# A change to a kernel

A Trainium2 kernel in Tile. Each change is traced through the code before it is run; then its result is given, and at the end why.

## The inputs

From the reference program:

~~~python
D_MODEL = 1024
BATCH = 1
SEQ = 1024
DEPTH = 1
DEC_BATCH = 1
DEC_SEQ = 1024
PAST_LEN = 128
N_META = 16
GRID_W = 64
HEAD_DIM = 64
N_Q_HEADS = 8
N_KV_HEADS = 2
ATTN_WIDTH = N_Q_HEADS * HEAD_DIM
KV_WIDTH = N_KV_HEADS * HEAD_DIM
LRU_WIDTH = D_MODEL - ATTN_WIDTH
LRU_BLOCKS = 8
LRU_BLOCK_W = LRU_WIDTH // LRU_BLOCKS
IN_WIDTH = ATTN_WIDTH + 2 * KV_WIDTH + 2 * LRU_WIDTH
CONV_W = 4
CONV_LEFT = 2
LRU_C = 8.0
ROPE_AXIS_DIM = HEAD_DIM // 2
ROPE_THETA = 10000.0
Q_BLOCK = 128
FFN_HIDDEN = -(-8 * D_MODEL // (3 * 256)) * 256
EPS = 1e-6
kernel_name = "hymba_griffin_axial_gqa_encoder"
_drawn_inputs = setup_inputs
def setup_inputs(seed: int = 0) -> dict:
    key = jax.random.key(seed)
    ks = jax.random.split(key, 24)
    f32 = jnp.float32
    nrm = lambda k, shape, scale: scale * jax.random.normal(k, shape, f32)
    gain = lambda k, shape: 1.0 + 0.02 * jax.random.normal(k, shape, f32)
    u = jax.random.uniform(ks[14], (DEPTH, 2, LRU_WIDTH), f32, minval=0.9, maxval=0.999)
    s = u ** (1.0 / LRU_C)
    lru_lam = jnp.log(s) - jnp.log1p(-s)
    return {
        "x_prompt": jax.random.normal(ks[0], (BATCH, SEQ, D_MODEL), f32),
        "x_sample": jax.random.normal(ks[1], (DEC_BATCH, DEC_SEQ, D_MODEL), f32),
        "meta_tokens": nrm(ks[2], (N_META, D_MODEL), 1.0),
        "norm_mix_g": gain(ks[3], (DEPTH, D_MODEL)),
        "w_in": nrm(ks[4], (DEPTH, D_MODEL, IN_WIDTH), D_MODEL ** -0.5),
        "q_norm_g": gain(ks[5], (DEPTH, HEAD_DIM)),
        "k_norm_g": gain(ks[6], (DEPTH, HEAD_DIM)),
        "conv_w": nrm(ks[7], (DEPTH, CONV_W, LRU_WIDTH), CONV_W ** -0.5),
        "conv_b": nrm(ks[8], (DEPTH, LRU_WIDTH), 0.01),
        "lru_w_a": nrm(ks[9], (DEPTH, 2, LRU_BLOCKS, LRU_BLOCK_W, LRU_BLOCK_W), LRU_BLOCK_W ** -0.5),
        "lru_b_a": nrm(ks[10], (DEPTH, 2, LRU_WIDTH), 0.01),
        "lru_w_x": nrm(ks[11], (DEPTH, 2, LRU_BLOCKS, LRU_BLOCK_W, LRU_BLOCK_W), LRU_BLOCK_W ** -0.5),
        "lru_b_x": nrm(ks[12], (DEPTH, 2, LRU_WIDTH), 0.01),
        "lru_lam": lru_lam,
        "attn_out_g": gain(ks[15], (DEPTH, ATTN_WIDTH)),
        "lru_out_g": gain(ks[16], (DEPTH, LRU_WIDTH)),
        "w_out": nrm(ks[17], (DEPTH, D_MODEL, D_MODEL), D_MODEL ** -0.5),
        "norm_ffn_g": gain(ks[18], (DEPTH, D_MODEL)),
        "w_gate_up": nrm(ks[19], (DEPTH, D_MODEL, 2 * FFN_HIDDEN), D_MODEL ** -0.5),
        "w_down": nrm(ks[20], (DEPTH, FFN_HIDDEN, D_MODEL), FFN_HIDDEN ** -0.5),
        "final_norm_g": gain(ks[21], (D_MODEL,)),
    }
def setup_inputs(seed=0):
    import zlib
    import numpy as np
    out = dict(_drawn_inputs(seed))
    spreads = {}
    factors = {'q_norm_g': 4.66,
     'k_norm_g': 4.675,
     'lru_b_a': 21.95,
     'lru_b_x': 8.0,
     'attn_out_g': 14.993,
     'lru_out_g': 15.025,
     'norm_ffn_g': 5.18,
     'final_norm_g': 7.489}
    for name, (base, spread) in spreads.items():
        noise = np.random.default_rng([zlib.crc32(name.encode()), seed]).standard_normal(out[name].shape)
        drawn = base * np.exp(spread * noise) if base else spread * noise
        out[name] = __import__('jax').numpy.asarray(drawn.astype(out[name].dtype))
    for name, factor in factors.items():
        out[name] = (out[name] * factor).astype(out[name].dtype)
    return out
~~~

## The kernel

This version passes the check below. Parts that the changes do not touch are left out, as marked.

~~~python
from contextlib import ExitStack
import concourse.bass as bass
import concourse.tile as tile
from concourse import mybir
from concourse._compat import with_exitstack
from concourse.masks import make_identity
F32 = mybir.dt.float32
F32R = mybir.dt.float32r
AF = mybir.ActivationFunctionType
ALU = mybir.AluOpType
AX = mybir.AxisListType
PSUM = bass.MemoryType.PSUM
P = 128
D = 1024
KD = D // P
NT = 1024
TT = NT // P
NM = 16
L = NT + NM
HD = 64
NH = 8
NKV = 2
LW = 512
CT = LW // P
# ... lines 25 to 39 left out
class Engine:
# ... lines 41 to 48 left out
    def __init__(self, eng, kind, plan):
        self.eng, self.kind, self.plan, self.free, self.sqrt = eng, kind, plan, 0.0, False
        self.cold, self.win, self.busy = True, 0, 0.0
    def clock(self, start, cost):
        while start >= (self.win + 1) * self.WINDOW:
# ... lines 54 to 59 left out
    def __getattr__(self, op):
        fn = getattr(self.eng, op)
        def emit(*args, **kw):
            plan = self.plan
# ... lines 64 to 68 left out
            ins = [a for a in aps if not any(a is o for o in aps[:1])]
            start = plan.ready(ins, outs)
            if op == "dma_start":
                start = max(start, plan.now, plan.dma)
                plan.dma = start + cols(out) * out.shape[0] * 4 / 340e3 + 0.1
                end = plan.end
                plan.done(ins, outs, plan.dma + 1.8)
                plan.end = end
                return fn(*args, **kw)
            if self.kind == "pe" and plan.depth == 0:
                plan.pace(max(start, self.free))
                start = plan.ready(ins, outs)
# ... lines 81 to 93 left out
            else:
                self.free = max(self.free, start, plan.now)
            self.free += cost
            plan.done(ins, outs, self.free + self.SYNC)
            if self.kind == "pe":
                plan.now = max(plan.now, self.free)
            return fn(*args, **kw)
        return emit
class Plan:
    LEAD = 0.3
    def __init__(self):
        self.now = self.end = self.dma = 0.0
        self.depth = 0
        self.tasks = []
        self.tiles = {}
        self.slots = {}
        self.last = {}
        self.bufs = {"rope_sm": 1, "_sm_": 4, "_ps_g_": 5, "_ps_d_": 3}
    @staticmethod
    def key(ap):
        dims = list(ap.ap)
        lo = ap.offset % dims[0][0] if dims[0][0] else ap.offset
        hi = lo + 1
        for st, n in dims[1:]:
            if st > 0:
                hi += st * (n - 1)
            else:
                lo += st * (n - 1)
        p0 = ap.offset // dims[0][0] if dims[0][0] else 0
        st, n = dims[1] if len(dims) > 2 else (0, 1)
        w = hi - lo - st * (n - 1)
        if not (w < st and n > 1):
            st, n, w = 0, 1, hi - lo
        return ap.tensor, (lo, hi, p0, p0 + dims[0][1], st, n, w)
# ... lines 128 to 135 left out
    def slot_free(self, tile):
        names = self.slots.get(tile.cap_key, ())
        n = next((n for tag, n in self.bufs.items() if tag in str(tile.cap_key)), 1)
        return self.last[names[-n]] if len(names) >= n else 0.0
    def ready(self, ins, outs):
        t = 0.0
        for aps, k in ((ins, 0), (outs, 1)):
            for ap in aps:
# ... lines 144 to 147 left out
                if d is None:
# ... lines 149 to 155 left out
    def done(self, ins, outs, end):
        self.end = max(self.end, end)
        for aps, k in ((ins, 1), (outs, 0)):
            for ap in aps:
# ... lines 160 to 162 left out
                if tile.name not in self.tiles:
                    self.slots.setdefault(tile.cap_key, []).append(tile.name)
# ... lines 165 to 167 left out
    def pace(self, start):
        while True:
            t = min((e[0] for e in self.tasks), default=1e9)
            if t > start:
                break
            self.now = max(self.now, t)
            self.tick()
    def spawn(self, g, wait=0.0):
        self.tasks.append([self.now + wait, g])
        return g
    def tick(self, us=0.0):
        self.now += us
        for e in list(self.tasks):
            if e[0] <= self.now + 1e-6:
                end, self.end = self.end, 0.0
                self.depth += 1
                try:
                    wait = next(e[1])
                    e[0] = max(self.now + 0.05, self.end - self.LEAD) if wait is None else self.now + wait
                except StopIteration:
                    self.tasks.remove(e)
                self.depth -= 1
# ... lines 190 to 199 stand in the diff
        while self.tasks:
            self.finish(*[e[1] for e in self.tasks])
@with_exitstack
def hymba_kernel(ctx, tc, ins, outs, dbg=None):
    nc = tc.nc
    plan = Plan()
    pe, act, dve, pool = (Engine(e, k, plan) for e, k in (
        (nc.tensor, "pe"), (nc.scalar, "act"), (nc.vector, "dve"), (nc.gpsimd, "pool")))
    sync = Engine(nc.sync, "sync", plan)
    spawn, tick, live, wait_for, finish, drain = (
        plan.spawn, plan.tick, plan.live, plan.wait_for, plan.finish, plan.drain)
    sb = ctx.enter_context(tc.tile_pool(name="sb", bufs=1))
    ctx.enter_context(tc.manual_schedule())
    def slot(tag, shape, dt=F32, name=None):
        return sb.tile(shape, dt, tag=tag, name=name or tag)
    def fv(ap):
        return ap.bitcast(F32)
    def dump(name, ap):
        if dbg is not None and name in dbg:
# ... lines 219 to 221 left out
    ones2 = sb.tile([P, 2], F32, name="ones2")
    dve.memset(ones2, 1.0)
    onec = ones2[:, 0:1]
    negh = sb.tile([P, TT], F32, name="negh")
    dve.memset(negh, -0.5)
    sm = ctx.enter_context(tc.tile_pool(name="sm", bufs=4))
    ropeC = {n: sb.tile([P, TT, HD], F32, name="ropeC" + n) for n in "qk"}
    ropeS = {n: sb.tile([P, TT, HD], F32, name="ropeS" + n) for n in "qk"}
    gk_b = sb.tile([P, HD], F32, name="gk_b")
    meta_lru = sb.tile([P, CT, NM], F32, name="meta_lru")
    convw = sb.tile([P, CT, 4], F32, name="convw")
    convb = sb.tile([P, CT], F32, name="convb")
    hb_a = sb.tile([P, 2, CT], F32, name="hb_a")
    hb_x = sb.tile([P, 2, CT], F32, name="hb_x")
    c2 = sb.tile([P, 2, CT], F32, name="c2")
    c2n = sb.tile([P, 2, CT], F32, name="c2n")
    c2d = sb.tile([P, 2, CT], F32, name="c2d")
    g_att = sb.tile([P, CT], F32, name="g_att")
    g_lru = sb.tile([P, CT], F32, name="g_lru")
# ... lines 241 to 244 left out
    def setup_rope(T_, arena):
# ... lines 246 to 251 left out
        rs = arena2[:, 512:1024].rearrange("p (t d) -> p t d", d=HD)
        sync.dma_start(out=rc, in_=ins["rope"][0].rearrange("(t p) d -> p t d", p=P))
        sync.dma_start(out=rs, in_=ins["rope"][1].rearrange("(t p) d -> p t d", p=P))
        yield 8.0
        for nm, g, scale in (("k", gk_b, 1.0), ("q", gq_b, 0.125)):
# ... lines 257 to 261 left out
            pool.tensor_tensor(ropeC[nm], rc, gs[:, None, :].to_broadcast([P, TT, HD]), ALU.mult)
            yield
            gv = gs.rearrange("p (a b c) -> p a b c", a=2, b=2)
            for a in range(2):
                for b in range(2):
                    c0 = a * 32 + b * 16
                    pool.tensor_tensor(
                        ropeS[nm][:, :, c0:c0 + 16],
                        rs[:, :, c0:c0 + 16],
                        gv[:, a, 1 - b, :][:, None, :].to_broadcast([P, TT, 16]),
# ... lines 272 to 274 left out
    def setup_lru(arena):
        with nc.allow_non_contiguous_dma(reason="small per-channel parameters"):
# ... lines 277 to 279 left out
            sync.dma_start(out=g_att, in_=ins["attn_out_g"][0].rearrange("(c p) -> p c", p=P))
# ... lines 281 to 289 left out
        ab, e, t, t2, acc, mx = (w(i) for i in range(6))
        dve.scalar_tensor_tensor(ab, lam, -1.0, lam, ALU.mult, ALU.max)
        act.activation(e, ab, AF.Exp, scale=-1.0)
        dve.tensor_scalar(t, e, 2.0, None, ALU.add)
        dve.reciprocal(t, t)
        dve.tensor_tensor(t, t, e, ALU.mult)
        dve.tensor_tensor(t2, t, t, ALU.mult)
        dve.memset(acc, 1.0 / 19.0)
        for k in range(8, -1, -1):
            dve.tensor_tensor(acc, acc, t2, ALU.mult)
            dve.tensor_scalar(acc, acc, 1.0 / (2 * k + 1), None, ALU.add)
# ... lines 301 to 303 left out
        dve.scalar_tensor_tensor(acc, acc, 2.0, mx, ALU.mult, ALU.add)
# ... lines 305 to 307 left out
    def rstd(src_ss, n, width, cols=1):
        ms = sm.tile([P, cols], F32, tag=f"ms{cols}", name="ms")
        pool.tensor_scalar(ms[:n], src_ss, 1.0 / width, EPS, ALU.mult, ALU.add)
        r = sm.tile([P, cols], F32, tag=f"rs{cols}", name="rs")
        pool.tensor_tensor(r[:n], ms[:n], negh[:n, :cols], ALU.pow)
        return r
    class WStream:
        def __init__(self, items, lo_eng, hi_dve=False):
# ... lines 316 to 319 left out
            self.raw = {}
            self.out = {}
            self.lo_eng = lo_eng
        def load(self):
# ... lines 324 to 327 left out
            raw = slot(f"wr{i % 2}", [P, 4, 256], name="wraw")
            for dst, src in self.items[i]:
                sync.dma_start(out=raw[:, :, dst], in_=src)
            self.raw[i] = raw
        def split(self, hi=None, lo=None):
# ... lines 333 to 336 left out
            raw = self.raw.pop(i)
            hi = slot(f"wh{i % 2}", [P, 4, 256], F32R, name="whi") if hi is None else hi
            lo = slot(f"wl{i % 2}", [P, 4, 256], F32R, name="wlo") if lo is None else lo
            if self.hi_dve and 4 <= i < 10:
                dve.tensor_copy(hi, raw)
            else:
                act.copy(hi, raw)
            self.lo_eng(i).tensor_tensor(lo, raw, fv(hi), ALU.subtract)
            self.out[i] = (hi, lo)
        def prime(self, n_split=1):
            self.load()
            self.load()
            for _ in range(n_split):
                self.split()
        def take(self, i, ahead=True):
            if ahead:
                while self.n_split < min(i + 2, len(self.items)):
                    self.split()
                    self.load()
            return self.out.pop(i)
    def wcols(w, kh, c0, n):
        return w[kh * 512:(kh + 1) * 512, c0:c0 + n].rearrange("(k p) c -> p k c", p=P)
    def mm3(out, lh, ll, rh, rl, first, last):
        pe.matmul(out, lhsT=lh, rhs=rh, start=first, stop=False)
        pe.matmul(out, lhsT=lh, rhs=rl, start=False, stop=False)
        pe.matmul(out, lhsT=ll, rhs=rh, start=False, stop=last)
    def chain(*gs):
        for g in gs:
            yield from g
    S_Q = [f"s{i}" for i in range(4)]
    S_Z = [f"s{i}" for i in range(4, 8)]
    S_K, S_C, S_CH, S_CL, S_XIN, S_GW, S_GR = (f"s{i}" for i in range(10, 17))
    w_in = ins["w_in"][0]
    w_out = ins["w_out"][0]
    def norm_task(src, dst, g_b, n):
        ss = sm.tile([P, 1], F32, tag="ss", name="ss")
        act.activation(dst[:n], src[:n], AF.Square, accum_out=ss[:n])
# ... lines 374 to 377 left out
    def trans_half(mk, xn, xs, c0, n, hf):
# ... lines 379 to 382 left out
        hi, lo = xs[hf][:, :, c0:c0 + n], xs[2 + hf][:, :, c0:c0 + n]
# ... lines 384 to 388 left out
        T.x = ins["x"][b]
        kv = [[(slice(0, 256), wcols(w_in, kh, 512, 256))] for kh in range(2)]
        items = []
        for ct in range(CT):
# ... lines 393 to 398 left out
        for c0 in (0, 256):
            for kh in range(2):
                items.append([(slice(0, 256), wcols(w_in, kh, c0, 256))])
        T.ws = WStream(items, lambda i: pool if i >= (4 if b else 2) else dve, True)
        T.xa, T.xb = (("XH0", "XL0"), ("XH1", "XL1"))[::1 if b == 0 else -1]
        T.xs = [None] * 4
        T.g = sm.tile([P, D], F32, tag="rope", name="gmix", bufs=1)
        T.xt = {}
        T.xn = {}
# ... lines 408 to 412 left out
        T.xt[t] = slot(XT_TAGS[t % 4], [P, D], name="xt")
        sync.dma_start(out=T.xt[t], in_=T.x[t * P:(t + 1) * P, :])
    def xnorm(T, t):
        T.xn[t] = slot(XN_TAGS[t % 4], [P, D], name="xn")
# ... lines 417 to 447 left out
    def p1(T, b):
        T.st = ExitStack()
        ps = T.ps = T.st.enter_context(tc.tile_pool(name="ps", bufs=1, space=PSUM))
        st = ExitStack()
        ps_a = st.enter_context(tc.tile_pool(name="ps_a", bufs=1, space=PSUM))
        T.tset, T.ti = (0, 1, 2), 0
        def bank(tag, shape, name):
            return (ps_a if tag[0] == "a" else ps).tile(shape, F32, tag=tag, name=name)
# ... lines 456 to 464 left out
        T.bank, T.bank_t = bank, bank_t
# ... lines 466 to 543 left out
        def kv_meta_post(kp):
# ... lines 545 to 548 left out
            tmp = slot(S_Q[3], [P, 512], name="ropem")[:NM, 0:256]
# ... lines 550 to 569 left out
        def q_mm(qc, wbase, order, ready):
            banks = []
            for kh in range(2):
                wh, wl = ws.take(wbase + kh)
                for t in range(TT):
# ... lines 575 to 580 left out
                    if t % 2 == 1 and kh == 1:
                        if not qtok:
                            wait_for(lambda: CT - 1 in live_g)
# ... lines 584 to 643 left out
        def conv_task(ct):
            xin, cs = xins[ct % 2], css[ct % 2]
# ... lines 646 to 653 left out
        def lru_task(ct):
# ... lines 655 to 665 left out
            cs = css[ct % 2]
# ... lines 667 to 698 left out
            mul = pool if ct < CT - 1 else dve
# ... lines 700 to 732 left out
        T.n_g = T.n_mm = T.n_kv = 0
        class LruMM:
# ... lines 735 to 739 left out
            def piece(self, ai, kh, evac=True):
                ct, lin = self.ct, ai < NPIN
                c0, c1 = self.cols(ai)
# ... lines 743 to 755 left out
            def evac(self, ai):
                ct, lin, o = self.ct, ai < NPIN, self.o[ai]
                c0, c1 = self.cols(ai)
# ... lines 759 to 761 left out
                if lin:
# ... lines 763 to 769 left out
                    if c1 == L:
                        lru_tasks.append(spawn(lru_task(ct)))
                else:
                    if ct not in z:
                        finish(*r0_tasks)
                        z[ct] = slot(S_Z[ct], [P, NT], name=f"z{ct}")
                    live_z.setdefault(ct, []).append(spawn(gelu_task(ct, o, c0 - NM)))
# ... lines 777 to 779 left out
            def rest(self, pins=range(NPIN)):
                for ais in (pins, range(NPIN, NPIN + 2)):
                    for kh in range(2):
                        for ai in ais:
                            self.piece(ai, kh)
                        if kh == 0 and ais is not pins:
# ... lines 786 to 791 left out
        def xm_task():
            xm = slot(S_C, [P, D], name="xm")
# ... lines 794 to 797 left out
            for hf in range(2):
                trans_half(bank_t, xmn, xs, 0, NM, hf)
        def split_task(bufs):
            for hi, lo in bufs:
                ws.split(hi, lo)
                ws.load()
                yield
        def kv_mm(t, tag, w, tmp):
            kp = bank(tag, [P, 1, 256], "qp0")
            for hf in range(2):
                tok_half(kp[:, 0], NM + t * P, P, *w[hf], hf, hf == 0, hf == 1)
                tick()
                yield
            r_tasks.append(spawn(kv_post(kp, t, 1, lambda n: (tmp[:, 0], tmp[:, 1]), [])))
        if b == 0:
            for hf in range(2):
                xs_alloc(T, hf)
            wx = slot("H", [P, 4, 4, 256], F32R, name="wx")
            xmn = slot(S_GR, [P, D], name="xmn")
            second = (wx[:, 0], wx[:, 1]), (wx[:, 2], wx[:, 3])
            xm = spawn(xm_task(), 9.0)
            early = spawn(split_task(second), 12.0)
            setup = slot(S_Z[3], [P, 1024], name="setup")
            rp, lr = spawn(setup_rope(T, setup)), spawn(setup_lru(setup), 20.0)
            nx = T.nx
            for t in range(TT + 1):
                if t + 2 < TT:
                    nx.append(spawn(xnorm(T, t + 2)))
                if t < TT:
                    finish(nx[t])
# ... lines 828 to 831 left out
                kv = kv_mm(t - 1, ("a2", "d0", "d1")[t % 3], first, ktmp[:, (t - 1) % 4]) if t else iter(())
                for hf in range(2):
                    if t < TT:
                        trans_half(bank_t, T.xn[t], xs, NM + t * P, P, hf)
                    tick()
                    next(kv, None)
                next(kv, None)
                if t == 4:
                    finish(early, xm)
# ... lines 841 to 847 left out
            mp = bank("t0", [NM, 256], "mp")
            for kh in range(2):
                tok_half(mp, 0, NM, *first[kh], kh, kh == 0, kh == 1)
            r_tasks.append(spawn(kv_meta_post(mp)))
        else:
            second = [tuple(slot(tag, [P, 4, 256], F32R, name="wkv") for tag in tags)
                      for tags in (("s6", "s7"), ("s3", "s5"))]
            early = spawn(split_task(second))
            mm0 = LruMM(0, first)
        mm0.rest(() if b == 0 else range(NPIN))
        if b == 1:
            finish(early)
            ktmp = sm.tile([P, 4, 2, P], F32, tag="rope", name="kropet", bufs=1)
            for t in range(TT):
                if t > 3:
                    finish(r_tasks[t - 4])
                for _ in kv_mm(t, ("a2", "a0", "a1", "d0")[t % 4], second, ktmp[:, t % 4]):
                    pass
        r0_tasks = list(r_tasks)
        T.n_kv = TT
        for ct in range(1, CT):
            LruMM(ct, (ws.take(2 + 2 * ct, False), ws.take(3 + 2 * ct, False))).rest()
        def z_task():
            while live(T.k_task):
                yield
            zw = T.zw = [slot(t, [P, CT, NT], F32R, name="zw") for t in T.xa]
            zs = T.zs = slot("wl0", [P, NT], name="zs")
            zq = slot("wh0", [P, NT], name="zq")
            for ct in range(CT):
                while live(lru_tasks[ct]):
                    yield
                act.mul(zw[0][:, ct], z[ct], g_lru[:, ct:ct + 1])
                act.activation(zs if ct == 0 else zq, z[ct], AF.Square)
                yield
                dve.scalar_tensor_tensor(zw[1][:, ct], z[ct], g_lru[:, ct:ct + 1], fv(zw[0][:, ct]),
                                         ALU.mult, ALU.subtract)
                if ct:
                    dve.tensor_tensor(zs, zs, zq, ALU.add)
                T.n_z = ct + 1
                yield
        def h_task():
            while live(T.k_task, *lru_tasks):
                yield
            T.h = slot("H", [P, TT, D], name="h")
            for t in range(TT):
                sync.dma_start(out=T.h[:, t, :], in_=T.x[t * P:(t + 1) * P, :])
        def k_prep():
            while T.n_g < CT:
                yield
            T.kh = kh_ = [slot(t, [P, L], F32R, name="kh") for t in (S_C, S_CH)]
            T.kl = kl_ = [slot(t, [P, L], F32R, name="kl") for t in (S_CL, S_GW)]
            tps = []
            for c0 in (0, 512, 1024):
                tp = bank(f"a{c0 // 512}", [P, 512], "ktp")
                tps.append(tp)
                if c0 < NT:
                    for i in range(4):
                        pe.transpose(tp[:, i * P:(i + 1) * P], ktok[:, c0 // P + i, :], idf)
# ... lines 906 to 909 left out
            for i, tp in enumerate(tps):
                cc = slice(i * 512, min(i * 512 + 512, L))
                n = cc.stop - cc.start
                for v in range(NKV):
                    same = slice(v * HD, (v + 1) * HD)
                    act.copy(kh_[v][same, cc], tp[same, :n])
                    parts.append((v, same, slice((1 - v) * HD, (2 - v) * HD), cc, tp[same, :n]))
            for v, same, other, cc, src in parts:
                dve.tensor_tensor(kl_[v][same, cc], src, fv(kh_[v][same, cc]), ALU.subtract)
                sync.dma_start(out=fv(kh_[v][other, cc]), in_=fv(kh_[v][same, cc]))
                sync.dma_start(out=fv(kl_[v][other, cc]), in_=fv(kl_[v][same, cc]))
        T.n_z = 0
        T.ropes = spawn(q_ropes())
        def ready(o):
            if o[0] == "t":
                wait_for(lambda: T.n_g == CT)
            if o[0] == "d":
                finish(*live_z[CT - 1][int(o[1]):int(o[1]) + 1])
        for _ in q_mm(0, 10, ("a0", "a1", "d0", "a2"), ready):
            pass
        T.q1 = q_mm(1, 12, ("d1", "t0", "t1", "d0"), ready)
        for kh, t in T.q1:
            if t == 0:
                T.k_task = spawn(k_prep())
                spawn(h_task())
            if t == TT - 1:
                break
        T.z_task = spawn(z_task())
        finish(T.k_task)
        st.close()
        T.r_done = r_done
        T.vst, T.qtok = vst, qtok
    def attention(T, b):
        vst, qtok, kh_, kl_ = T.vst, T.qtok, T.kh, T.kl
        bank, bank_t = T.bank, T.bank_t
# ... lines 945 to 952 stand in the diff
                w_h, w_l = wt(ct)
# ... lines 954 to 964 stand in the diff
            raw = slot(f"wr{ck % 2}", [P, CT, 256], name="wlraw")
            sync.dma_start(out=raw, in_=w_out[LW:, ck * 256:(ck + 1) * 256].rearrange("(k p) c -> p k c", p=P))
            return raw
        def wl_split(ck, raw):
            hi = slot(("wh1", "s7")[ck % 2], [P, CT, 256], F32R, name="wLh")
            lo = slot(("wl1", "wl0")[ck % 2], [P, CT, 256], F32R, name="wLl")
            act.copy(hi, raw)
            for ct in range(CT):
                yield
                pool.tensor_tensor(lo[:, ct], raw[:, ct], fv(hi[:, ct]), ALU.subtract)
            wl_t[ck] = (hi, lo)
        def out_l():
            raws = [wl_raw(0), wl_raw(1)]
            while live(T.z_task):
                yield
            sp = bank("t2", [P, TT, 2], "sp")
            for t in range(TT):
                pe.matmul(sp[:, t, :], lhsT=T.zs[:, t * P:(t + 1) * P], rhs=ones2, start=True, stop=True)
            ssl = sm.tile([P, TT], F32, tag="ssl", name="ssl")
            dve.tensor_copy(ssl, sp[:, :, 0])
            rl = rstd(ssl, P, LW, TT)
            def splits(cks):
                for ck in cks:
                    yield from wl_split(ck, raws.pop(0))
                    if ck < 2:
                        raws.append(wl_raw(ck + 2))
            spawn(splits((0, 1)))
            for ck in range(4):
                while ck not in wl_t:
                    yield
                yield
                hi, lo = wl_t[ck]
# ... lines 997 to 1029 stand in the diff
            wait_for(lambda: len(T.r_done.get((pr // 2, qb * 2), "")) > 2)
            tp = bank("t2", [P, 256], "qtp")
            for s in range(2):
                pe.transpose(tp[:, s * P:(s + 1) * P], qtok[qb][:, s, pr * P:(pr + 1) * P], idf)
            e, o = qs_t[:, pr % 2, 0, :], qs_t[:, pr % 2, 1, :]
            act.copy(e[0:64], tp[0:64])
            act.copy(o[64:128], tp[64:128])
            later.append(lambda: dve.tensor_tensor(e[64:128], tp[0:64], fv(e[0:64]), ALU.subtract))
            later.append(lambda: dve.tensor_tensor(o[0:64], tp[64:128], fv(o[64:128]), ALU.subtract))
        KC = [(0, 348), (347, 348), (694, 346)]
        p_t = {}
        nm_t = {}
        def scores(j):
            hh, s = (j // 2) % NH, j % 2
            v = hh // 4
            q = qs_t[:, (hh // 2) % 2, hh % 2, s * P:(s + 1) * P]
            for c, (k0, n) in enumerate(KC):
                pe.matmul(S[:, c, :n], lhsT=q, rhs=kh_[v][:, k0:k0 + n], start=True, stop=False)
                pe.matmul(S[:, c, :n], lhsT=q, rhs=kl_[v][:, k0:k0 + n], start=False, stop=True)
        def rowmax(j):
            m3 = sm.tile([P, 4], F32, tag="m3", name="m3")
# ... lines 1051 to 1054 left out
        def expo(j):
            wait_for(lambda: T.n_z >= min(j, 3))
            nm = nm_t.pop(j)[:, 3:4]
            pt = slot(p_tags[j % 4], [P, 3 * 347], name="pexp")
            ssum = sm.tile([P, 1], F32, tag="ssum", name="ssum")
            act.activation(pt.rearrange("p (a b) -> p a b", a=3), S[:, :, :347], AF.Exp, bias=nm, accum_out=ssum)
            p_t[j] = (pt, ssum)
        def normalise(j):
            pt, ssum = p_t[j]
            r = sm.tile([P, 1], F32, tag="rsum", name="rsum")
            dve.reciprocal(r, ssum)
            pool.tensor_tensor(pt[:, :L], pt[:, :L], r.to_broadcast([P, L]), ALU.mult)
        def p_trans(j, part):
            u = (j // 2) % 2
            pt = p_t[j][0]
            cols = slice((j % 2) * P, (j % 2 + 1) * P)
# ... lines 1071 to 1073 left out
                pe.transpose(tp[:, i, :], pt[:, k * P:(k + 1) * P], idf)
            ks = slice(part * 4, part * 4 + 4)
            hi, lo = pt_b[u][:, 0, ks, cols], pt_b[u][:, 1, ks, cols]
            act.copy(hi, tp)
            later.append(lambda: dve.tensor_tensor(lo, tp, fv(hi), ALU.subtract))
        def p_trans_meta(hd):
            u = hd % 2
            tp = bank("t2", [NM, 256], "ptmp")
            for s in range(2):
                pe.transpose(tp[:, s * P:(s + 1) * P], p_t.pop(2 * hd + s)[0][:, NT:L], idf)
            act.copy(pt_m[:, u, 0, :], tp)
            later.append(lambda: dve.tensor_tensor(pt_m[:, u, 1, :], tp, fv(pt_m[:, u, 0, :]), ALU.subtract))
        at_t = {}
        def pv(hd):
            qb, hh = hd // NH, hd % NH
# ... lines 1089 to 1095 stand in the diff
                    pe.matmul(o, lhsT=vst[:, k, v, :], rhs=pt_b[u][:, s, k, :], start=(k == 0 and s == 0), stop=False)
                if k == 3:
                    yield
            for s in range(2):
                pe.matmul(o, lhsT=vmeta[:, v, :], rhs=pt_m[:, u, s, :], start=False, stop=(s == 1))
            keep = slice((hh % 2) * HD, (hh % 2 + 1) * HD)
            other = slice((1 - hh % 2) * HD, (2 - hh % 2) * HD)
            dst = at_t[qb][keep, hh // 2, :]
            act.copy(dst, o[other])
# ... lines 1105 to 1150 stand in the diff
            while T.a_done < 1 or live(T.ropes):
                yield
            g2 = sm.tile([P, D], F32, tag="rope", name="gffn", bufs=1)
            sync.dma_start(out=g2, in_=bcast_rows(ins["norm_ffn_g"][0]))
            yield 4.0
            for t in range(TT):
                while not X2_FREE[t]():
                    yield
                x2.append(slot(X2S[t], [P, D], name="x2n"))
# ... lines 1160 to 1166 stand in the diff
        def flush():
            for f in later:
                f()
            later.clear()
        flush()
        for j in range(-1, NSUB + 2):
            if 0 <= j < NSUB:
                normalise(j)
            if j + 1 < NSUB:
                scores(j + 1)
                rowmax(j + 1)
            flush()
            tick(TK)
            if j == 1:
                assert next(T.q1, None) is None
                pt_b.extend(slot(t, [P, 2, TT, 256], F32R, name="pt") for t in T.xb)
            if 0 <= j - 1 < NSUB:
                p_trans(j - 1, 0)
                flush()
            if j + 1 < NSUB:
                expo(j + 1)
            tick(TK)
            if j >= 3 and j % 2 == 1:
                pvs = pv((j - 3) // 2)
            next(pvs, None)
            if j < 1:
                for _ in range(4):
                    next(T.q1)
            elif not next(filler, None):
                next(filler, None)
            if 0 <= j - 1 < NSUB:
                p_trans(j - 1, 1)
                if j % 2 == 0:
                    p_trans_meta((j - 1) // 2)
            if (j + 3) % 4 == 0 and 4 <= j + 3 < NSUB:
                qs_prep((j + 3) // 16, ((j + 3) // 4) % 4)
            T.n_sub = j + 2
# ... lines 1204 to 1223 stand in the diff
        h = T.h
        out = outs[b]
        st = ExitStack()
        ps_g = st.enter_context(tc.tile_pool(name="ps_g", bufs=5, space=PSUM))
        ps_d = st.enter_context(tc.tile_pool(name="ps_d", bufs=3, space=PSUM))
        ws = T.ws2
        x2a = [slot(t, [P, 4, NT], F32R, name="x2" + t) for t in T.xa]
        xs = [T.x2s[0], x2a[0], T.x2s[1], x2a[1]]
        def x2t(hf, ts):
# ... lines 1233 to 1239 stand in the diff
            raw = slot((S_CH, S_CL)[t % 2], [P, D], name="wdraw")
            sync.dma_start(out=raw, in_=ins["w_down"][0, t * P:(t + 1) * P, :])
            if t % 3 == 1:
                both = slot("V", [P, 2, D], F32R, name="wdv")
                hi, lo = both[:, 0], both[:, 1]
            else:
                a_, b_ = ("s6", "s7") if t % 3 == 0 else (S_K, S_C)
                hi = slot(a_, [P, D], F32R, name="wdh")
                lo = slot(b_, [P, D], F32R, name="wdl")
# ... lines 1249 to 1255 stand in the diff
            for kh in range(2):
                wh, wl = ws.take(2 * t + kh)
                begin(kh)
# ... lines 1259 to 1269 stand in the diff
                        sg = slot(S_XIN if i == 1 else S_GW, [P, 2, 512], name="silu")
                        act.activation(sg[:, 0], g, AF.Tanh, scale=0.5)
                        dve.scalar_tensor_tensor(sg[:, 1], sg[:, 0], 1.0, g, ALU.add, ALU.mult)
                        dve.scalar_tensor_tensor(sg[:, 0], sg[:, 1], 0.5, u, ALU.mult, ALU.mult)
                        act.copy(ah[:, c0:c0 + 512], sg[:, 0])
                        dve.tensor_tensor(al[:, c0:c0 + 512], sg[:, 0], fv(ah[:, c0:c0 + 512]), ALU.subtract)
            act_t[t] = (ah, al)
        def down(ts, tmps=None):
            for t in range(TT):
                for hf in range(2):
                    op = ps_d.tile([P, 512], F32, tag="d", name="dn")
                    cs_ = slice(hf * 512, hf * 512 + 512)
                    for i, ht in enumerate(ts):
                        ah, al = act_t[ht]
                        wh, wl = wd_t[ht]
                        mm3(op, ah[:, t * P:(t + 1) * P], al[:, t * P:(t + 1) * P], wh[:, cs_], wl[:, cs_],
                            i == 0, i == len(ts) - 1)
                    if tmps is None or hf == 0:
                        dve.tensor_tensor(h[:, t, cs_], op, h[:, t, cs_], ALU.add)
                    else:
                        tmp = tmps[:, t % 2]
                        act.copy(tmp, op)
                        pool.tensor_tensor(h[:, t, cs_], tmp, h[:, t, cs_], ALU.add)
                    yield t, hf
        def final(t, junk):
            ss = sm.tile([P, 2], F32, tag="ssf", name="ssf")
            for hf in range(2):
                jk = mk_g([P, 512], "jk") if junk is None else junk[:, hf * 512:hf * 512 + 512]
                act.activation(jk, h[:, t, hf * 512:hf * 512 + 512], AF.Square, accum_out=ss[:, hf:hf + 1])
            yield
            pool.tensor_tensor(ss[:, 0:1], ss[:, 0:1], ss[:, 1:2], ALU.add)
            r = rstd(ss[:, 0:1], P, D)
            yield
# ... lines 1303 to 1315 stand in the diff
        gf_b = slot(S_GR, [P, D], name="gfin")
        sync.dma_start(out=gf_b, in_=bcast_rows(ins["final_norm_g"]))
        if nxt is None:
            groups = [[t, t + 1] for t in range(0, NHT - 4, 2)] + [[NHT - 4], [NHT - 3, NHT - 2, NHT - 1]]
        else:
            groups = [[t, t + 1] for t in range(0, NHT, 2)]
        mk_d = lambda sh, nm: ps_d.tile(sh, F32, tag="d", name=nm)
        mk_g = lambda sh, nm: ps_g.tile(sh, F32, tag="g", name=nm)
        nxt_gu = 2
        def begin(kh):
            if kh == 0:
                xload_all(nxt, (0, 2, 3))
                nxt.ws.load()
                xload_all(nxt, (4, 5, 1))
                nxt.ws.load()
                nxt.xdone = set()
                nxt.nx = [spawn(xnorm_all(nxt, ts, mk_d), w) for ts, w in (((0, 3, 5), 3.5), ((2, 4, 1), 5.0))]
            else:
                nxt.ws.split()
                xs_alloc(nxt, 0)
                nxt.tr = spawn(xtrans_all(nxt, 0, (0, 2, 3, 4, 5, 1), mk_d, 0.8))
        for i, g in enumerate(groups):
            while nxt_gu <= min(NHT - 1, g[-1] + 1):
                wd_load(nxt_gu)
                if nxt is not None and nxt_gu == NHT - 1:
                    p1_begin(nxt, b + 1)
                    sync.dma_start(out=nxt.g, in_=bcast_rows(ins["norm_mix_g"][0]))
                    gu(nxt_gu, begin=begin)
                else:
                    gu(nxt_gu)
                nxt_gu += 1
            if i + 1 < len(groups):
                for _ in down(g):
                    pass
        assert nxt_gu == NHT
        if nxt is not None:
# ... lines 1352 to 1356 left out
            def rest():
                spawn(xnorm_all(nxt, (6, 7), mk_g), 3.0)
                while live(nxt.tr):
                    yield
                yield from xtrans_all(nxt, 1, (0, 2, 3, 4, 5, 1), mk_g, 0.8)
                for hf in range(2):
                    yield from xtrans_all(nxt, hf, (6, 7), mk_g, 0.8)
            rest_t = spawn(rest())
            for _ in down(groups[-1]):
                tick()
            finish(rest_t)
            junk = slot("s2", [P, D], name="junk")
            def finals():
                for t in range(TT):
                    yield from final(t, junk)
            nxt.after = spawn(finals(), 1.0)
        else:
            for t, hf in down(groups[-1]):
                tick()
                if hf == 1:
                    spawn(final(t, None))
            drain()
        st.close()
    def ffn_stream(T):
        wgu = ins["w_gate_up"][0]
        items = []
        for t in range(NHT):
            for kh in range(2):
                items.append([
                    (slice(0, 128), wcols(wgu, kh, t * P, P)),
                    (slice(128, 256), wcols(wgu, kh, HID + t * P, P)),
                ])
        T.ws2 = WStream(items, lambda i: pool if i % 2 else dve)
# ... lines 1390 to 1393 left out
    for T in trunks:
        T.ffn_begin = lambda T=T: ffn_stream(T)
    T = trunks[0]
# ... lines 1397 to 1404 left out
    T.nx = []
    for t in range(2):
        T.nx.append(spawn(xnorm(T, t)))
        finish(T.nx[t])
# ... lines 1409 to 1414 left out
_INS = ['meta_tokens', 'norm_mix_g', 'w_in', 'q_norm_g', 'k_norm_g', 'conv_w', 'conv_b',
        'lru_w_a', 'lru_b_a', 'lru_w_x', 'lru_b_x', 'lru_lam', 'attn_out_g', 'lru_out_g', 'w_out',
# ... lines 1417 to 1426 left out
def build(inputs, dbg_shapes=None):
# ... lines 1428 to 1440 left out
    outs = [nc.dram_tensor(f"out_{i}", (1, NT, D), F32, kind="ExternalOutput").ap()[0] for i in range(2)]
# ... lines 1442 to 1445 left out
def kernel(**inputs):
# ... lines 1447 to 1449 left out
    return tuple(r.results[0][f"out_{i}"] for i in range(2))
~~~

## The check

Each version is built for the chip and then run in the instruction-level simulator with its race detector on. The run must end, and the outputs must be finite and agree with the reference within bounds. A version can fail by a data race, a semaphore race, a deadlock, NaN or inf, wrong values, a read of memory that it has not written, or a refusal by the build. The simulator fills memory that was never written with NaN and refuses most reads of bytes that still belong to an earlier tile. Tile gives a tile its slot at its first write; tiles of one tag take their slots in the order in which the code first writes them, while other ready work may be reordered; a deadlock over slots is found when the kernel is built.

## Change 1, to the kernel above

~~~diff
--- before.py
+++ after.py
@@ -190,10 +190,12 @@
                 self.end = max(self.end, end)
     def live(self, *gs):
         return any(e[1] is g for e in self.tasks for g in gs)
+    def idle(self):
+        self.now = max(self.now, min(e[0] for e in self.tasks))
+        self.tick()
     def wait_for(self, cond):
         while not cond():
-            self.now = max(self.now, min(e[0] for e in self.tasks))
-            self.tick()
+            self.idle()
     def finish(self, *gs):
         self.wait_for(lambda: not self.live(*gs))
     def drain(self):
@@ -945,8 +947,10 @@
         T.tset = (0, 1)
         S = T.st.enter_context(tc.tile_pool(name="ps_s", bufs=1, space=PSUM)).tile([P, 3, 512], F32, name="S")
         dve.memset(S[:, 2, 346:348], NEG)
-        def out_block(aw, wt, t, c0, n, r, tmp=None):
-            op = bank("d1", [P, 512], "op")[:, :n]
+        n_op = [0]
+        def out_block(aw, wt, t, c0, n, r):
+            n_op[0] += 1
+            op = bank("d0" if T.n_pv == 4 * NH and n_op[0] % 2 else "d1", [P, 512], "op")[:, :n]
             cs_ = slice(c0, c0 + n)
             for ct in range(CT):
                 a_h, a_l = aw(ct)
@@ -954,11 +958,7 @@
                 mm3(op, a_h, a_l, w_h, w_l, ct == 0, ct == CT - 1)
                 if ct < CT - 1 and (n == 512 or ct == 1):
                     yield
-            if tmp is None:
-                dve.scalar_tensor_tensor(T.h[:, t, cs_], op, r, T.h[:, t, cs_], ALU.mult, ALU.add)
-            else:
-                act.mul(tmp[:, c0 // 512], op, r)
-                pool.tensor_tensor(T.h[:, t, cs_], tmp[:, c0 // 512], T.h[:, t, cs_], ALU.add)
+            dve.scalar_tensor_tensor(T.h[:, t, cs_], op, r(), T.h[:, t, cs_], ALU.mult, ALU.add)
             yield True
         wl_t = {}
         def wl_raw(ck):
@@ -997,33 +997,38 @@
                 for t in range(TT):
                     yield from out_block(
                         lambda ct: (T.zw[0][:, ct, t * P:(t + 1) * P], T.zw[1][:, ct, t * P:(t + 1) * P]),
-                        lambda ct: (hi[:, ct, :], lo[:, ct, :]), t, ck * 256, 256, rl[:, t:t + 1])
+                        lambda ct: (hi[:, ct, :], lo[:, ct, :]), t, ck * 256, 256, lambda: rl[:, t:t + 1])
+                    T.n_l += 1
                 if ck < 2:
                     spawn(splits((ck + 2,)))
                 if ck == 2:
                     T.wa_task = spawn(wa_task())
-            T.l_done = True
         pt_b = []
         p_tags = [S_GR, "s4", "s5", "s6"]
         pt_m = slot(S_K, [NM, 2, 2, 256], F32R, name="ptm")
         qs_t = slot(S_XIN, [P, 2, 2, 256], F32R, name="qs")
-        wa = []
-        T.l_done = False
-        def wa_raw(ct):
-            raw = slot(f"wr{ct % 2}", [P, D], name="woraw")
-            sync.dma_start(out=raw, in_=w_out[ct * P:(ct + 1) * P, :])
+        T.n_l = T.n_wa = T.n_prep = T.n_pv = T.a_done = T.n_x2 = T.n_sub = 0
+        def wa_raw(i):
+            hf, pr = divmod(i, 2)
+            raw = slot(f"wr{pr}", [P, 2, 512], name="woraw")
+            sync.dma_start(out=raw, in_=w_out[pr * 256:pr * 256 + 256, hf * 512:hf * 512 + 512].rearrange(
+                "(k p) c -> p k c", p=P))
             return raw
         def wa_task():
             raws = [wa_raw(0), wa_raw(1)]
-            while not T.l_done:
-                yield
-            wa.extend(slot(t, [P, CT, D], F32R, name="wA") for t in T.xa)
-            for ct in range(CT):
-                act.copy(wa[0][:, ct], raws[ct])
-                (dve, pool)[ct % 2].tensor_tensor(wa[1][:, ct], raws[ct], fv(wa[0][:, ct]), ALU.subtract)
-                if ct + 2 < CT:
-                    raws.append(wa_raw(ct + 2))
-                yield 2.0
+            for i in range(4):
+                hf, pr = divmod(i, 2)
+                while T.n_l < (3 * TT + 4, 4 * TT)[hf]:
+                    yield
+                cs = slice(hf * 512, hf * 512 + 512)
+                act.copy(T.zw[0][:, 2 * pr:2 * pr + 2, cs], raws[i])
+                yield
+                for k, eng in enumerate((dve, pool)):
+                    eng.tensor_tensor(T.zw[1][:, 2 * pr + k, cs], raws[i][:, k], fv(T.zw[0][:, 2 * pr + k, cs]), ALU.subtract)
+                if i < 2:
+                    raws.append(wa_raw(i + 2))
+                yield
+                T.n_wa = i + 1
         NSUB = 4 * NH * 2
         later = []
         def qs_prep(qb, pr):
@@ -1089,7 +1094,7 @@
             u = hd % 2
             v = hh // 4
             if hh == 0:
-                at_t[qb] = slot(("wh0", "s0", "s1", "wh0")[qb], [P, CT, 256], name="attnT")
+                at_t[qb] = slot(("wh0", "s0")[qb % 2], [P, CT, 256], name="attnT")
             o = bank("d0", [P, 256], "pvo")
             for k in range(TT):
                 for s in range(2):
@@ -1105,46 +1110,56 @@
             dve.tensor_tensor(dst, o[keep], dst, ALU.add)
             T.n_pv = hd + 1
             yield
+        a_t = {}
+        def a_prep():
+            for qb in range(4):
+                for ct in range(CT):
+                    while T.n_pv < qb * NH + 2 * ct + 2 or T.a_done < qb or T.n_l < 3 * TT:
+                        yield
+                    at = at_t[qb]
+                    if ct == 0:
+                        a_t[qb] = tuple(slot(t, [P, CT, 256], F32R, name=t + "a") for t in ("wh1", "wl1"))
+                    ah, al = a_t[qb]
+                    act.mul(ah[:, ct], at[:, ct], g_att[:, ct:ct + 1])
+                    yield
+                    dve.scalar_tensor_tensor(al[:, ct], at[:, ct], g_att[:, ct:ct + 1], fv(ah[:, ct]), ALU.mult, ALU.subtract)
+                    yield
+                    act.activation(at[:, ct], at[:, ct], AF.Square)
+                    yield
+                    if ct:
+                        pool.tensor_tensor(at[:, 0], at[:, 0], at[:, ct], ALU.add)
+                        yield
+                    T.n_prep += 1
         def out_a(qb):
-            at = at_t.pop(qb)
-            ah = slot("wh1", [P, CT, 256], F32R, name="ah")
-            al = slot("wl1", [P, CT, 256], F32R, name="al")
-            asq = slot("wl0", [P, CT, 256], name="asq")
-            act.activation(asq, at, AF.Square)
-            for ct in range(CT):
-                act.mul(ah[:, ct], at[:, ct], g_att[:, ct:ct + 1])
-                dve.scalar_tensor_tensor(al[:, ct], at[:, ct], g_att[:, ct:ct + 1], fv(ah[:, ct]), ALU.mult, ALU.subtract)
-            T.a_begun = qb + 1
-            pool.tensor_tensor(asq[:, 0:2], asq[:, 0:2], asq[:, 2:4], ALU.add)
-            pool.tensor_tensor(asq[:, 0], asq[:, 0], asq[:, 1], ALU.add)
-            oat = slot("s7", [P, 2, 512], name="oat") if qb < 3 else None
-            yield
-            yield
-            sp = bank("t2", [P, 2, 2], "spa")
-            for s in range(2):
-                pe.matmul(sp[:, s, :], lhsT=asq[:, 0, s * P:(s + 1) * P], rhs=ones2, start=True, stop=True)
-            ssa = sm.tile([P, 2], F32, tag="ssa", name="ssa")
-            dve.tensor_copy(ssa, sp[:, :, 0])
-            ra = rstd(ssa, P, LW, 2)
-            for s in range(2):
-                for hf in range(2):
+            ah, al = a_t[qb]
+            rs = []
+            def ra(s):
+                if not rs:
+                    sp = bank("t2", [P, 2, 2], "spa")
+                    for i in range(2):
+                        pe.matmul(sp[:, i, :], lhsT=at_t[qb][:, 0, i * P:(i + 1) * P], rhs=ones2, start=True, stop=True)
+                    ssa = sm.tile([P, 2], F32, tag="ssa", name="ssa")
+                    dve.tensor_copy(ssa, sp[:, :, 0])
+                    rs.append(rstd(ssa, P, LW, 2))
+                return rs[0][:, s:s + 1]
+            for hf in range(2):
+                while T.n_wa < 2 * hf + 2:
+                    yield False
+                for s in range(2):
                     yield from out_block(
                         lambda ct: (ah[:, ct, s * P:(s + 1) * P], al[:, ct, s * P:(s + 1) * P]),
-                        lambda ct: (wa[0][:, ct, hf * 512:hf * 512 + 512], wa[1][:, ct, hf * 512:hf * 512 + 512]),
-                        qb * 2 + s, hf * 512, 512, ra[:, s:s + 1], oat)
+                        lambda ct: tuple(w[:, ct, hf * 512:hf * 512 + 512] for w in T.zw),
+                        qb * 2 + s, hf * 512, 512, lambda: ra(s))
             T.a_done = qb + 1
-        T.n_pv = T.a_begun = T.a_done = T.n_x2 = T.n_sub = 0
         def fill():
             yield from out_l()
-            while len(wa) == 0 or live(T.wa_task):
-                yield
             for qb in range(4):
-                while T.n_pv < (qb + 1) * NH:
-                    yield
+                while T.n_prep < (qb + 1) * CT:
+                    yield False
                 yield from out_a(qb)
         x2 = T.x2 = []
-        X2S = ["s2", "s0", "s1", "s3", S_C, S_GW, S_XIN, S_GR]
-        X2_FREE = [lambda: T.a_done > 0, lambda: T.a_begun > 1, lambda: T.a_done > 1 and T.a_begun > 2,
+        X2S = ["s1", "s7", "s2", "s3", S_C, S_GR, S_XIN, S_GW]
+        X2_FREE = [lambda: T.a_done > 0, lambda: T.a_done > 0, lambda: T.a_done > 1 and T.n_sub > 46,
                    lambda: T.a_done > 1 and T.n_sub > 60] + [lambda: T.a_done > 2 and T.n_sub >= NSUB] * 2 + \
                   [lambda: T.a_done > 3] * 2
         def x2norm():
@@ -1160,7 +1175,13 @@
                 yield from norm_task(T.h[:, t, :], x2[t], g2, P)
                 T.n_x2 = t + 1
                 yield
+        def ffn_start():
+            while T.a_done < 3:
+                yield
+            T.ffn_begin()
+        ffn_t = spawn(ffn_start())
         spawn(x2norm())
+        spawn(a_prep())
         filler = fill()
         pvs = iter(())
         qs_prep(0, 0)
@@ -1204,20 +1225,18 @@
             tick(TK)
         for _ in pvs:
             pass
-        while T.a_begun < 4:
-            next(filler)
-        for _ in range(2):
-            next(filler)
-        T.ffn_begin()
         xs = T.x2s = [slot(t, [P, 4, NT], F32R, name="x2" + t) for t in T.xb]
         early = []
-        for _ in filler:
+        for step in filler:
+            if step is False:
+                plan.idle()
             tick()
-            while len(early) < min(T.n_x2, 4):
+            while len(early) < T.n_x2:
                 t = len(early)
                 trans_half(bank_t, x2[t], [xs[0], None, xs[1]], t * P, P, 0)
                 early.append(t)
         T.n_early = len(early)
+        finish(ffn_t)
         dump(f"h1{b}", T.h)
         T.st.close()
     def ffn(T, b, nxt):
@@ -1233,7 +1252,9 @@
             for t in ts:
                 wait_for(lambda: T.n_x2 > t)
                 trans_half(lambda sh, nm: ps_d.tile(sh, F32, tag="d", name=nm), T.x2[t], xs, t * P, P, hf)
-                yield
+                done[hf].add(t)
+                yield
+        done = [set(range(T.n_early)), set()]
         act_t = {}
         wd_t = {}
         def wd_load(t):
@@ -1249,7 +1270,7 @@
             act.copy(hi, raw)
             pool.tensor_tensor(lo, raw, fv(hi), ALU.subtract)
             wd_t[t] = (hi, lo)
-        def gu(t, side=iter(()), begin=lambda kh: None):
+        def gu(t, side=None, begin=lambda kh: None):
             accs = [ps_g.tile([P, 512], F32, tag="g", name="gu") for _ in range(4)]
             ah = slot(f"s{2 * (t % 3)}", [P, NT], F32R, name="acth")
             al = slot(f"s{2 * (t % 3) + 1}", [P, NT], F32R, name="actl")
@@ -1259,11 +1280,13 @@
                 for i in range(4):
                     w0 = (i % 2) * P
                     c0 = (i // 2) * 512
+                    while side and not done[kh] >= set(range(c0 // P, c0 // P + 4)):
+                        next(side)
                     for k in range(4):
                         kk = kh * 4 + k
                         mm3(accs[i], wh[:, k, w0:w0 + P], wl[:, k, w0:w0 + P],
                             xs[kh][:, k, c0:c0 + 512], xs[2 + kh][:, k, c0:c0 + 512], kk == 0, kk == KD - 1)
-                        if k % 2:
+                        if side and k % 2:
                             next(side, None)
                     if kh == 1 and i % 2 == 1:
                         g, u = accs[i - 1], accs[i]
@@ -1303,13 +1326,10 @@
             dve.scalar_tensor_tensor(h[:, t, :], h[:, t, :], r, gf_b, ALU.mult, ALU.mult)
             sync.dma_start(out=out[t * P:(t + 1) * P, :], in_=h[:, t, :])
             yield
-        for _ in x2t(0, range(T.n_early, 4)):
+        side = chain(x2t(0, range(T.n_early, 4)), x2t(1, range(4)), x2t(0, range(max(4, T.n_early), 8)), x2t(1, range(4, 8)))
+        gu(0, side)
+        for _ in side:
             pass
-        side = chain(x2t(0, range(4, 8)), x2t(1, range(8)))
-        for _ in range(2):
-            next(side)
-        gu(0, side)
-        assert next(side, None) is None
         wd_load(0)
         wd_load(1)
         gu(1)
~~~

### Trace

1. Hunks in order.
- `Plan.idle`: host-side refactor of `wait_for`.
- `out_block`: `op` alternates banks "d0"/"d1" once `T.n_pv == 32`; `r` becomes a callable; the `tmp` path goes.
- `out_l`: counts `T.n_l`; `T.l_done` goes.
- `wa_raw`/`wa_task`: raw is [P,2,512] in `wr{pr}`; the split is written into `T.zw` in place, with no new `wA` tiles.
- `pv`: `at_t` tags become wh0, s0, wh0, s0.
- `a_prep` (new task): allocates wh1/wl1, squares `at` in place; `out_a` computes `ra` lazily in bank "t2".
- `X2S`/`X2_FREE`: new tags and conditions.
- `ffn_start` task calls `T.ffn_begin()` at `a_done >= 3`.
- Tail: idles on `False`, transposes up to `T.n_x2`, `finish(ffn_t)`.
- `x2t`/`gu`: `done` sets gate the matmuls; new `side` order.

2. Does `wa_task` overwrite `zw` tokens that `out_l` still reads? `out_l` reads `T.zw[*][:, ct, t*P:(t+1)*P]`, with `n_l = 8*ck + t + 1` after block (ck, t). The hf=0 write covers columns 0:512, tokens t=0..3, and is held until `n_l >= 28`, which is after ck=3, t=3, the last reader of those columns. The hf=1 write covers 512:1024 and is held until 32. Both are writes after reads in one tile, traced in that order, and Tile tracks them. i=0..3 cover ct pairs {0,1},{2,3} for each half: rows `pr*256 + k*128 + p` equal `ct*128 + p`. `out_a` reads half hf only after `n_wa >= 2*hf+2`. Coverage is complete.

3. Raw slots. `wa_task` is spawned after ck=2; `wl_raw(2)` in wr0 and `wl_raw(3)` in wr1 were consumed by splits that set `wl_t[2]` and `wl_t[3]`, except that split 3 may be in flight; the old code allocated the same two tags at the same point. Size 2×512×4 = 4 KiB equals the old [P, D]. `wa_raw(i+2)` is allocated after both subtracts on `raws[i]` are traced; i=2 maps to wr0, i=3 to wr1, matching the freed slot. The Pool subtract touches SBUF only.

4. wh1/wl1 in `a_prep`. Split ck=2 holds wh1/wl1; its last read is ck=2, t=7, at `n_l = 24`, and the guard is `T.n_l < 3 * TT`. Split ck=3 uses s7/wl0. For qb>0 the guard `T.a_done < qb` holds the allocation until `out_a(qb-1)` has traced all reads of `ah`, `al`. `out_a` starts at `n_prep >= (qb+1)*4`, after all four `ah[:, ct]`, `al[:, ct]` writes. Closed by those two guards.

5. In-place squares. `at[:, ct]` is filled by heads 2ct and 2ct+1, and the guard needs `n_pv >= qb*8 + 2ct + 2`. Order per ct: mul, the DVE `al` read, Square, then the Pool add into `at[:, 0]`. ct=0 is squared before any add. The sum equals the former `asq[:, 0]`, and `pv` never rewrites a finished ct.

6. Is `at_t[qb+2]` written while `at_t[qb]` is still to be read? This is the tightest place. `pv(hd)` is created at j = 2hd+3, and the printed `slot` line has no guard on `a_done`. wh0 is retaken at hd=16 (allocated j=35, first written j=36); s0 at hd=24 (j=51/52). `at_t[0]` is last read in `ra(0)`, at the end of the first block of `out_a(0)`.
Filler steps from j=1: `elif not next(filler): next(filler)`. A 256-wide block yields None at ct=1, then True: two steps, one j. `out_l` has 32 blocks, so at least 32 j, plus waiting steps: per ck one bare `yield`, plus those for `z_task` and `wl_t`. The bare yield pairs with the next block's None, leaving True alone in the next j: each ck costs 9 j (j: yield+None; next j: True; then seven more blocks). With the earliest start at j=1, four ck take j=1..36. So `out_l` ends no earlier than j=36, and any wait on `T.z_task` or `wl_t` pushes it later; `splits` is spawned in the first step, so `wl_t[0]` is absent then, which adds at least one j.

7. Consequence. `out_a(0)` begins at j≥37, and its 512-wide block yields three times before `r()`, so `ra(0)` is traced at j≥39. `a_prep` for qb=0 needs `n_l >= 24`, about j≥28. `pv(16)`: at j=35 `next(pvs)` allocates the wh0 tile and runs k=0..3; at j=36 it runs `act.copy(dst, o[other])` into `at_t[2]`. The new wh0 tile is thus first written in trace order at j=36, before the PE read of `at_t[0][:, 0]` at j≥39.

8. Check against the passing code. There `at_t[2]` had its own tag "s1", and wh0 was retaken only at hd=24, j=52, consistent with `out_a(0)` running near j=40 and `X2_FREE` using `n_sub > 46`. Could left-out loop lines advance the filler faster? The loop body is printed through `T.n_sub = j + 2`, followed by `tick(TK)` in the diff context; filler advances only in the printed branch. A total count: 65 j carry 36 for `out_l`, then each 512 block (None, None | None, True) takes two j, 8 j per qb. `a_done` reaches 1 near j=45, 2 near j=53, 3 near j=61, agreeing with `a_done > 2 and n_sub >= NSUB`. Correction to step 7: the block takes two j, so `ra(0)` lands at j≥38; still after 36.

9. Follow the cycle. wh0 has one buffer, so `act.copy(dst, ...)` at j=36 needs `at_t[0]` released, which needs the `spa` matmul. The kernel runs under `tc.manual_schedule()`; what that does to reordering is not stated, and the Trainium skill does not say. The data dependencies decide regardless where possible. The skill page "PSUM — Partial Sum Buffer" states that ScalarE's queue is strict FIFO and matmuls complete in program order. In trace order ACT stalls at j=36; later ACT copies out of "t" banks and `expo` sit behind it; PE at j=37 needs S (read by `expo`), transposes' banks, and "d0" for `pv(17)`, all ahead of the `spa` matmul. That closes a cycle. With free reordering, bank "t2" still binds: `p_trans_meta` (even j) allocates "t2" at j=38 and beyond in code order, and its copy into `pt_m[:, u]` must follow `pv` reads. `ptmp` for hd=18 (j=38) needs `pt_m` u=0 reads of `pv(16)`, which are matmuls that can complete. If `spa` falls after hd=19 (j=40), that copy needs `pv(17)`, which needs "d0", held by `pv(16)` until the stalled copy. A delay of two j over the minimum makes the cycle schedule-free; `z_task` is still live for the first j (`expo` waits on `T.n_z`), so that delay is expected.

10. Same hazard for s0: `at_t[3]` is written at j=52 while `ra` of `out_a(1)` falls near j=47 or later; marginal, behind step 9.

11. Remaining places. "d0" alternation starts only after the last `pv`. s7 for x2[1] is free after ck=3. `gu(0)`: kh=0 needs all of hf=0, the chain supplies it in order, and extra `next(side, None)` calls only run ahead. `xs` in `T.xb` is allocated after the last `pv`. `x2a` in `T.xa` follows the last `zw` read. s1 as x2[0] must finish both halves before `al` of `gu(0)` is written at kh=1, i=1: `done[1]` ⊇ 0..3 by then. `ffn_begin` lines are partly left out.

12. Weighing. The fault met first is the unguarded reuse of wh0 by `at_t[2]`, written at j=36 while `at_t[0]` is read at j≥38. The forecast is a slot deadlock found at build. The uncertainty is the j count and how far the scheduler reorders; a stale-tile read is the second possibility.

Verdict before the run: it deadlocks (chance of passing: 30 in 100).

### Result

The version deadlocked.

~~~text
DeadlockException: Deadlock detected!
Tile woraw_4679 (needed by I-4680, InstDMACopy from kernel.py::77) is waiting for a slot of tag 'wr0' of pool 'sb' (bufs=1); all of that tag's slots are held by woraw_4331.
Tile attnT_4385 (needed by I-4450, InstTensorCopy from kernel.py::100) is waiting for a slot of tag 'wh0' of pool 'sb' (bufs=1); all of that tag's slots are held by attnT_2433.
Tile pvo_4509 (needed by I-4510, InstMatmult from kernel.py::100) is waiting for a slot of tag 'd0' of pool 'ps' (bufs=1); all of that tag's slots are held by pvo_4386.
If the tiles on a line above must be live at the same time, raise bufs= for their tag or give some of them another tag.
  line 1468, in kernel: nc, arrays = build(inputs)
  line 1463, in build: with tile.TileContext(nc) as tc:
~~~

## Trying a fix

Steps 6 and 9 found this. attnT_4385 is at_t[2], stopped by attnT_2433 (at_t[0]) on wh0; pvo_4509 waits for pvo_4386, whose copy is stalled; woraw_4679 waits for woraw_4331 behind it. pv must advance filler until a_done reaches qb - 1, which covers s0 too.

~~~diff
--- before.py
+++ after.py
@@ -1095,4 +1095,7 @@
             v = hh // 4
             if hh == 0:
+                while T.a_done < qb - 1:
+                    if next(filler) is not True:
+                        plan.idle()
                 at_t[qb] = slot(("wh0", "s0")[qb % 2], [P, CT, 256], name="attnT")
             o = bank("d0", [P, 256], "pvo")
~~~

Every read of at_t[0] and at_t[1] is now traced before wh0 or s0 is taken again. At that point later is empty, so no bank has a pending copy, and n_pv of 16 or 24 satisfies a_prep. Idling on every step but True lets wa_task and the splits advance; x2norm keeps the task list filled. The risks are the longer run of d1 blocks inside pv and a second fault in the new tail or in left-out lines. Chance of passing: 77 in 100.

The patched version passed the check.

The run confirms that the wait in `pv`, which acts at qb=2 and qb=3, breaks the cycle; the patched version was not run on a chip. The patch cures the fault. It gives up interleaving: whatever remains of `out_l` and `out_a(0)` is traced before `pv(16)` starts, and whatever remains of `out_a(1)` before `pv(24)` starts. It asks for slightly more than the slot, whose last reader is the `spa` matmul in the first of four blocks. That `at_t[3]` needed its wait on "s0" was not tested alone.

## Why change 1 failed

The deciding rule is in the message: a tile waits while all slots of its tag are held. The Trainium skill's page "PSUM — Partial Sum Buffer" adds that matmuls start and complete in program order. Before the change `at_t[2]` had "s1", "wh0" was retaken only at hd=24 (written at j=52), and the old `out_a` read `at` only at its start.

On a chip. The build stops while the instructions are being ordered, so no program exists and nothing reaches a chip.

The trace in hindsight. Steps 6 and 7 decided it: the write at j=36 precedes the `spa` read. Step 7's "`ra(0)` is traced at j≥39" holds: with the extra trip for `wl_t[0]` noted in step 6, `out_a(0)` begins at j≥38 and its first block takes two trips; step 8's j≥38 leaves that extra trip out. Step 8 cites `n_sub > 46` under the passing code, but that guard stands only in the changed version. Step 9's in-order cycle through "wh0" and "d0" matches the message. Its link through S at j=37 is wrong: `expo(37)` is traced at j=36 ahead of the stalled copy, so S holds PE back only from j=38. Its second argument, through "t2" and `pt_m`, rested on a guessed delay of two trips, and the message does not name those tiles. Steps 9 and 11 leaned on things not printed (what `manual_schedule` does, lines near `ffn_begin`). The build's deadlock rules out the stale-tile read as the first failure. Steps 8 and 10 date `out_a(1)` as if it followed `out_a(0)` at once. `a_prep` starts on qb=1 only when `a_done` is 1, and `fill` then waits for `n_prep` to reach 8, so those dates for `out_a(1)` are only lower bounds.

To carry over. When a change shortens the tag rotation of a single-buffer tile or moves that tile's last read later, count the loop trip of the new tile's first write against the trip of the old tile's last read. Then check whether instructions queued between the two need a bank or slot that the stalled write keeps from being freed, or stand behind that write in its engine's queue.
